# A change to a kernel

A Trainium2 kernel in raw Bass. Each change is traced through the code before it is run; then its result is given, and at the end why.

## The inputs

From the reference program:

~~~python
D_MODEL = 1024
BATCH = 1
SEQ = 256
DEPTH = 1
DEC_BATCH = 8
DEC_SEQ = 4
PAST_LEN = 2048
PAGE_SIZE = 128
D_MIX = D_MODEL
D_RET = D_MIX // 2
D_MOBA = D_MIX - D_RET
RET_HEADS = 4
RET_DK = D_RET // RET_HEADS
RET_DV = D_RET // RET_HEADS
RET_CHUNK = 128
MOBA_HEADS = 8
MOBA_HD = D_MOBA // MOBA_HEADS
MOBA_BLOCK = 256
MOBA_TOPK = 3
MOBA_Q_BLOCK = 64
N_EXPERTS = 32
TOP_K = 4
D_FF = D_MODEL
SWIGLU_LIMIT = 7.0
SWIGLU_ALPHA = 1.702
ROPE_BASE = 10000.0
EPS = 1e-5
D_IN = 4 * D_RET + 3 * D_MOBA
SPLIT_POINTS = (D_RET, 2 * D_RET, 3 * D_RET, 4 * D_RET, 4 * D_RET + D_MOBA, 4 * D_RET + 2 * D_MOBA)
NEG = -1e30
kernel_name = 'hymba_retention_moba_moe_step'
_drawn_inputs = setup_inputs
def setup_inputs(seed: int = 0) -> dict:
    key = jax.random.key(seed)
    ks = jax.random.split(key, 18)
    f32 = jnp.float32
    n_pages = PAST_LEN // PAGE_SIZE
    n_used = DEC_BATCH * n_pages
    n_phys = n_used + n_used // 4
    def nrm(k, shape, s):
        return jax.random.normal(k, shape, f32) * s
    return {
        'x_prompt': nrm(ks[0], (BATCH, SEQ, D_MODEL), 1.0),
        'x_sample': nrm(ks[1], (DEC_BATCH, DEC_SEQ, D_MODEL), 1.0),
        'cache_k': nrm(ks[2], (DEPTH, n_phys, PAGE_SIZE, MOBA_HEADS, MOBA_HD), 1.0),
        'cache_v': nrm(ks[3], (DEPTH, n_phys, PAGE_SIZE, MOBA_HEADS, MOBA_HD), 1.0),
        'state_ret': nrm(ks[4], (DEPTH, DEC_BATCH, RET_HEADS, RET_DK, RET_DV), 0.3),
        'page_table': jax.random.permutation(ks[5], n_phys)[:n_used].reshape(DEC_BATCH, n_pages).astype(jnp.int32),
        'norm1_g': 1.0 + nrm(ks[6], (DEPTH, D_MODEL), 0.02),
        'w_in': nrm(ks[7], (DEPTH, D_MODEL, D_IN), D_MODEL ** -0.5),
        'ret_norm_g': 1.0 + nrm(ks[8], (DEPTH, D_RET), 0.02),
        'w_out': nrm(ks[9], (DEPTH, D_MIX, D_MODEL), D_MIX ** -0.5),
        'norm2_g': 1.0 + nrm(ks[10], (DEPTH, D_MODEL), 0.02),
        'router_w': nrm(ks[11], (DEPTH, D_MODEL, N_EXPERTS), D_MODEL ** -0.5),
        'router_b': nrm(ks[12], (DEPTH, N_EXPERTS), 0.01),
        'w_gate_up': nrm(ks[13], (DEPTH, N_EXPERTS, D_MODEL, 2 * D_FF), D_MODEL ** -0.5),
        'b_gate_up': nrm(ks[14], (DEPTH, N_EXPERTS, 2 * D_FF), 0.01),
        'w_down': nrm(ks[15], (DEPTH, N_EXPERTS, D_FF, D_MODEL), D_FF ** -0.5),
        'b_down': nrm(ks[16], (DEPTH, N_EXPERTS, D_MODEL), 0.01),
        'final_norm_g': 1.0 + nrm(ks[17], (D_MODEL,), 0.02),
    }
def setup_inputs(seed=0):
    import zlib
    import numpy as np
    out = dict(_drawn_inputs(seed))
    spreads = {}
    factors = {'b_gate_up': 8.0, 'b_down': 8.0, 'final_norm_g': 2.853}
    for name, (base, spread) in spreads.items():
        noise = np.random.default_rng([zlib.crc32(name.encode()), seed]).standard_normal(out[name].shape)
        drawn = base * np.exp(spread * noise) if base else spread * noise
        out[name] = __import__('jax').numpy.asarray(drawn.astype(out[name].dtype))
    for name, factor in factors.items():
        out[name] = (out[name] * factor).astype(out[name].dtype)
    return out
~~~

## The kernel

This version passes the check below. Parts that the changes do not touch are left out, as marked.

~~~python
from contextlib import ExitStack
import numpy as np
import concourse.bass as bass
from concourse import mybir
F32 = mybir.dt.float32
I32 = mybir.dt.int32
U32 = mybir.dt.uint32
ALU = mybir.AluOpType
ACT = mybir.ActivationFunctionType
AXX = mybir.AxisListType.X
P = 128
D = 1024
KC = D // P
LP = 256
NS = 32
SEQS = 8
PAGES = 16
TILES = 3
TOK = LP + NS
COLS = (P, P, NS)
E = 32
F2 = 2048
SLOTS = 64
PAIRS = E // 2
ROUNDS = -(-TOK // SLOTS)
# ... lines 26 to 29 left out
RH = 4
MH = 8
SCALE = 64 ** -0.5
# ... lines 33 to 38 left out
GAMMA = [1.0 - 2.0 ** (-5 - h) for h in range(RH)]
def shape_constants():
    parts = []
    def put(name, a):
        full = np.zeros((P, a.shape[1]), np.float32)
        full[: a.shape[0]] = a
# ... lines 45 to 50 stand in the diff
    ang = [(p.astype(np.float32)[:, None] * inv[None]).astype(np.float32) for p in pos]
    for name, f in (("cos", np.cos), ("sin", np.sin)):
        t = np.zeros((P, TILES * half), np.float32)
# ... lines 54 to 73 left out
    put("k_dec", kd)
    put("causal", np.where(n[None, :] <= n[:, None], 0.0, NEG))
# ... lines 76 to 82 stand in the diff
    valid = np.ones((P, TILES))
    valid[NS:, 2] = 0.0
    put("before8", np.tile(np.tril(np.ones((8, 8)), -1).reshape(1, 64), (P, 1)))
    put("valid", valid)
    first_late = sum(a.shape[1] for _, a in parts)
    put("iota", np.tile(np.arange(ROUNDS * SLOTS, dtype=np.float32), (P, 1)))
    put("earlier", np.triu(np.ones((P, P)), 1))
    put("ones", np.ones((P, P)))
    table, at = {"late": (first_late, 0)}, 0
    for name, a in parts:
        table[name] = (at, a.shape[1])
        at += a.shape[1]
    return table, np.ascontiguousarray(np.concatenate([a for _, a in parts], 1))
class Ring:
    def __init__(self, banks, full, empty):
        self.banks, self.full, self.empty, self.n, self.base = banks, full, empty, 0, 0
    def bank(self):
        return self.banks[self.n % 2]
    def wait_empty(self, pe):
        if self.n >= 2:
            pe.wait_ge(self.empty, self.base + (self.n - 1))
    def filled(self, instruction):
        instruction.then_inc(self.full, 1)
        self.n += 1
        return self.n
    def wait_full(self, eng):
        eng.wait_ge(self.full, self.base + (self.n + 1))
    def emptied(self, instruction):
        instruction.then_inc(self.empty, 1)
        self.n += 1
        return self.n
    def loop(self, base):
        self.base = base
    def leave(self, passes, per_pass):
        self.base = 0
        self.n += (passes - 1) * per_pass
def build_kernel(nc, t, table, outs):
    with ExitStack() as ctx:
        def sem(name):
            return ctx.enter_context(nc.semaphore(name))
# ... lines 123 to 126 left out
        psum = ctx.enter_context(nc.psum_tensor("psum", [P, 8, 512], F32))
        def at(start, *dims):
            flat = arena[:, start:start + int(np.prod(dims))]
            if len(dims) == 1:
                return flat
            names = "abcd"[:len(dims)]
            return flat.rearrange(f"p ({' '.join(names)}) -> p {' '.join(names)}",
                                  **dict(zip(names, dims)))
        gu = at(0, KC, F2)
        win = at(0, 3, KC, 512)
# ... lines 137 to 143 stand in the diff
        rot_q = at(DN, TILES, RH, P)
        rot_k = at(DN + 1536, TILES, RH, P)
# ... lines 146 to 152 left out
        def const(name):
            a, n = table[name]
            return consts[:, a:a + n]
        ident = const("ident")
# ... lines 157 to 159 left out
        stat = at(cur, 64); cur += 64
        own_s = at(cur, 2, NS); cur += 2 * NS
        sm = at(cur, 2, 64); cur += 128
        pm = at(cur, 64); cur += 64
        page_sb = at(cur, SEQS * PAGES)[0:1].bitcast(I32); cur += SEQS * PAGES
# ... lines 165 to 170 stand in the diff
        z = at(Z, 3, TILES, 512)
        mv_s = at(cur, 512); cur += 512
        SR = cur; cur += 4096
        s_raw = at(SR, 2, PAGES * P)
# ... lines 175 to 183 stand in the diff
        out_s0, out_s1 = mv_s, pt_sb[:, 0, :]
        assert cur <= WORDS, cur
# ... lines 186 to 225 left out
        before = at(Q + 1114, 2, 64)
# ... lines 227 to 241 left out
        AHEAD = 2
# ... lines 243 to 247 left out
        x_s = t["x_sample"].rearrange("s i d -> (s i) d")
        w_in = t["w_in"][0].rearrange("(k p) e -> p k e", p=P)
# ... lines 250 to 258 stand in the diff
        consts_in, tables_in, gains_in, pages_in, router_in = map(sem, (
# ... lines 260 to 274 stand in the diff
        mvs_ready, mk_stored, mv_stored = map(sem, ("mvs_ready", "mk_stored", "mv_stored"))
        rot_done, kdec_ready, qdec_ready, vblk_ready = map(sem, (
            "rot_done", "kdec_ready", "qdec_ready", "vblk_ready"))
        state_new, state_stored, st2_ready = map(sem, ("state_new", "state_stored", "st2_ready"))
        sig_ready, var_ready, std_ready, ret_ready = map(sem, (
            "sig_ready", "var_ready", "std_ready", "ret_ready"))
        wo_full, y_zero, y_ready, y_std, y_rstd, hn_ready = map(sem, (
            "wo_full", "y_zero", "y_ready", "y_std", "y_rstd", "hn_ready"))
        lg_full, d4_ready, e4_ready, gates_ready, rank_full = map(sem, (
            "lg_full", "d4_ready", "e4_ready", "gates_ready", "rank_full"))
        gt_full, rank_ready, moe_zero = map(sem, ("gt_full", "rank_ready", "moe_zero"))
        over_ready, work_ready = sem("over_ready"), sem("work_ready")
        gu_in = [sem(f"gu_in{i}") for i in range(KC)]
        gu_odd_in = [sem(f"gu_odd_in{i}") for i in range(AHEAD)]
# ... lines 289 to 300 left out
        mark = {}
        block = ctx.enter_context(nc.Block())
        def wait_all(engine, marks):
            for semaphore, value in marks:
                engine.wait_ge(semaphore, value)
        def extra_pairs(engine):
            engine.wait_ge(over_ready, 1)
            return engine.value_load(n_over_i[0:1, 0:1], min_val=0, max_val=EXTRA)
        def load_pages(engine, seqs, done, cache, g, i, wait):
            pages = {}
            for s in seqs:
                row = page_sb[0:1, bass.ds(i * 4 + PAGES * (4 * g + s), 4)]
                pages[s] = nc.values_load_multi_w_load_instructions(
                    row, engines=[engine.engine], min_val=0, max_val=n_phys - 1)[1]
            for j in range(4):
                wait(j)
# ... lines 317 to 326 stand in the diff
            V = Ring((2, 3), d_full, d_empty)
            mm, tr = nc.tensor.matmul, nc.tensor.transpose
            def transposes(ring, blocks, rows=P):
                ring.wait_empty(pe)
                b = ring.bank()
                col = 0
                for src in blocks:
                    m = src.shape[1]
                    last = tr(psum[0:m, b, col:col + rows], src, ident[0:rows, 0:rows])
                    col += rows
                return ring.filled(last)
            def project(b, after_first=lambda: None):
                w = win[:, b % 3]
                pe.wait_ge(win_in[b % 3], 16 * (b // 3 + 1))
                lhs = h_t
                marks = []
                for tile, ring in ((0, A), (1, V)):
                    ring.wait_empty(pe)
                    for k in range(KC):
                        last = mm(psum[:, ring.bank(), :], lhs[:, k, tile * P:(tile + 1) * P],
                                  w[:, k, :], start=k == 0, stop=k == KC - 1)
                    marks.append((ring, ring.filled(last)))
                    if tile == 0:
                        after_first()
                ring = V if b % 2 else A
                ring.wait_empty(pe)
                for k in range(KC):
                    for j in range(4):
                        last = mm(psum[NS * j:NS * (j + 1), ring.bank(), 0:P],
                                  lhs[:, k, LP:TOK], w[:, k, j * P:(j + 1) * P],
                                  start=k == 0, stop=k == KC - 1)
                marks.append((ring, ring.filled(last)))
                mark[f"block{b}"] = (ring.full, ring.n)
                mark[f"z{b}"] = [(r.empty, n) for r, n in marks]
                return marks
            def evacuated(marks):
                for ring, n in marks:
                    pe.wait_ge(ring.empty, n)
            def z_transposes(slot, sample_ring, before=()):
                got = []
                for tile, ring in ((0, A), (1, V), (2, sample_ring)):
                    r = COLS[tile]
# ... lines 369 to 376 stand in the diff
            transposes(V, [gain_in[0:20, :]], 20)
            for tile in range(2):
                pe.wait_ge(x_in[tile], 16)
                for ring, k0 in ((A, 0), (V, 4)):
                    n = transposes(ring, [x_sb[:, tile, k * P:(k + 1) * P] for k in range(k0, k0 + 4)])
            pe.wait_ge(x_scaled, 1)
# ... lines 383 to 433 stand in the diff
                n = transposes(A, [s_raw[:, g, (4 * q + j) * P:(4 * q + j + 1) * P] for j in range(4)])
                mark[f"pt{v}"] = (a_full, n)
                return n
# ... lines 437 to 457 stand in the diff
            def o_transposes(g):
# ... lines 459 to 465 stand in the diff
                V.wait_empty(pe)
                heads = HEADS0[4 * u:4 * u + 4] if u < 2 else HEADS1[2 * (u - 2):2 * (u - 2) + 2]
# ... lines 468 to 478 left out
            pe.wait_ge(p_probs, 1)
            for u in range(6):
# ... lines 481 to 487 stand in the diff
                for c in range(2):
                    for u in range(2):
# ... lines 490 to 577 left out
            pe.wait_ge(d_empty, sc[2])
            pe.wait_ge(state_in, 16)
            sample_retention_output()
            def sample_state(h):
                pe.wait_ge(vblk_ready, h + 1)
                for half in range(2):
                    V.wait_empty(pe)
                    last = mm(psum[:, V.bank(), :], k_dec[0:NS, 2, h, :],
                              v_blk[0:NS, 4 * half:4 * half + 4, :], start=True, stop=True)
# ... lines 587 to 593 stand in the diff
            pt = p_transposes(6)
# ... lines 595 to 597 left out
            pe.wait_ge(a_empty, n_st1)
            retention_output(0)
            retention_output(1)
            pe.wait_ge(own_ready, 1)
            output_part(1, 0, 5, attention)
            sample_state(2)
            pe.wait_ge(o_norm, 1)
            pe.wait_ge(win_in[2], 16 * 3)
# ... lines 606 to 759 left out
        def _(act):
            A = Ring((0, 1), a_full, a_empty)
            chain = [0]
            def link(ins):
                chain[0] += 1
                ins.then_inc(act_step, 1)
                act.wait_ge(act_step, chain[0])
            def copy(out, in_, scale=1.0):
                return nc.scalar.activation(out, in_, ACT.Copy, scale=scale)
            def evacuate(out, rows=P, width=512):
                A.wait_full(act)
                A.emptied(copy(out, psum[0:rows, A.bank(), 0:width]))
            def evacuate_sample(out):
                A.wait_full(act)
                for j in range(4):
                    ins = copy(out[:, P * j:P * (j + 1)], psum[NS * j:NS * (j + 1), A.bank(), 0:P])
                A.emptied(ins)
# ... lines 777 to 782 left out
            def evacuate_t(dst, tile):
                w = COLS[tile]
                A.wait_full(act)
                A.emptied(copy(dst[:, 0:4, tile * P:tile * P + w],
                               psum[:, A.bank(), 0:4 * w].rearrange("p (c w) -> p c w", c=4)))
# ... lines 788 to 794 left out
            def square_root(tiles):
                nc.scalar.activation(stat[:, 3 + tiles.start:3 + tiles.stop], stat[:, tiles], ACT.Sqrt,
                                     scale=1.0 / D, bias=const("eps")).then_inc(x_rms, 1)
            square(2)
            square_root(slice(2, 3))
            act.wait_ge(x_rstd, 1)
            copy(x_sb[0:NS, 2, :], x_sb[0:NS, 2, :], scale=stat[0:NS, 8:9]).then_inc(x_scaled, 1)
            act.wait_ge(d_empty, 1)
# ... lines 803 to 806 left out
            square(1)
# ... lines 808 to 835 stand in the diff
                    s = s_raw[:, g, 256 * b:256 * (b + 1)]
                    ins = nc.scalar.activation(s, s, ACT.Exp, bias=sm[:, g, 24 + b:25 + b],
                                               scale=SCALE, accum_out=sm[:, g, 40 + b:41 + b])
                ins.then_inc(probs_ready, 1)
                nc.scalar.activation(own_s[:, g, :], own_s[:, g, :], ACT.Exp,
                                     bias=sm[:, g, 32:33], scale=SCALE,
                                     accum_out=sm[:, g, 48:49]).then_inc(own_probs, 1)
            def evacuate_pt(v):
                if v >= 2:
# ... lines 845 to 851 stand in the diff
                ins = nc.scalar.activation(s_prompt[:, b, :], s_prompt[:, b, :], ACT.Exp,
                                           bias=pm[:, 16 + b:17 + b], scale=SCALE,
                                           accum_out=pm[:, 32 + b:33 + b])
            for h in range(MH):
                s = s_prompt[:, 8 + 2 * h:10 + 2 * h, :]
                ins = nc.scalar.activation(s, s, ACT.Exp, bias=pm[:, 24 + h:25 + h], scale=SCALE,
                                           accum_out=pm[:, 40 + h:41 + h])
            ins.then_inc(p_exp, 1)
            evacuate_pt(1)
            act.wait_ge(mk_stored, 32)
# ... lines 862 to 961 left out
        def _(dve):
# ... lines 963 to 965 left out
            def link(ins):
                chain[0] += 1
                ins.then_inc(dve_step, 1)
                dve.wait_ge(dve_step, chain[0])
            def evacuate(out, rows=P, width=512):
                V.wait_full(dve)
                V.emptied(v.tensor_copy(out, psum[0:rows, V.bank(), 0:width]))
            def evacuate_sample(out):
                V.wait_full(dve)
                for j in range(4):
                    ins = v.tensor_copy(out[:, P * j:P * (j + 1)], psum[NS * j:NS * (j + 1), V.bank(), 0:P])
                V.emptied(ins)
            def evacuate_scaled(dst, w, tile, chunks, gains):
                V.wait_full(dve)
                for n, k in enumerate(chunks):
                    ins = v.tensor_scalar(dst[:, k, tile * P:tile * P + w],
# ... lines 982 to 984 left out
            def evacuate_t(dst, tile):
                w = COLS[tile]
                V.wait_full(dve)
# ... lines 988 to 993 stand in the diff
            evacuate_scaled(h_t, P, 0, range(4, 8), gain)
            evacuate_scaled(h_t, P, 1, range(4, 8), gain)
            dve.wait_ge(x_rms, 2)
            v.reciprocal(stat[:, 6:8], stat[:, 3:5]).then_inc(x_rstd, 1)
            dve.wait_ge(x_rstd, 2)
            dve.wait_ge(zeroed, 2)
            def evacuate_block(slot):
# ... lines 1001 to 1028 stand in the diff
                v.reduce_sum(gate, s, axis=AXX)
                link(v.reduce_max(peak, s, axis=AXX))
# ... lines 1031 to 1041 left out
                link(v.reduce_max(w[:, 35:36], own_s[:, g, :], axis=AXX))
                link(v.reduce_max(w[:, 33:34], w[:, 34:36], axis=AXX))
# ... lines 1044 to 1055 stand in the diff
                for c in range(4):
                    for u in range(2):
                        dst = mix_t[64 * u:64 * (u + 1), 4 + c, LP + 16 * g:LP + 16 * (g + 1)]
                        ins = v.tensor_copy(dst.rearrange("p (s i) -> p s i", s=4),
# ... lines 1060 to 1069 stand in the diff
                V.wait_full(dve)
                if u < 2:
                    ins = v.tensor_tensor(s_prompt[:, 4 * u:4 * u + 4, :],
                                          psum[:, V.bank(), :].rearrange("p (b t) -> p b t", b=4),
                                          causal.unsqueeze(1).broadcast_to([P, 4, P]), ALU.add)
                else:
                    h = 2 * (u - 2)
                    dst = s_prompt[:, 8 + 2 * h:12 + 2 * h, :].rearrange("p (h b) t -> p h b t", h=2)
                    src = psum[:, V.bank(), :].rearrange("p (h b t) -> p h b t", h=2, b=2)
# ... lines 1079 to 1082 left out
            dve.wait_ge(d_empty, n)
# ... lines 1084 to 1329 left out
            def final_norm(tile):
# ... lines 1331 to 1335 left out
                v.scalar_tensor_tensor(y_out[0:w, tile, :], y[0:w, tile, :], r[0:w], f_gain[0:w, :],
                                       ALU.mult, ALU.mult).then_inc(yo_ready, 1)
# ... lines 1338 to 1344 left out
        def _(pool):
            g_ = nc.gpsimd
            chain = [0]
            def link(ins):
                chain[0] += 1
                ins.then_inc(pool_step, 1)
# ... lines 1351 to 1382 stand in the diff
            wait_all(pool, mark["prompt_o"])
            t1, t2 = tmp[:, :, :, 0:64], tmp[:, :, :, 64:128]
            for slot, dst, waits in ((0, rot_q, mark["z3"]), (1, rot_k, mark["z4"])):
                wait_all(pool, waits)
                src = z[:, slot].rearrange("p t (h d) -> p t h d", h=RH)
# ... lines 1388 to 1395 left out
                pool.sem_inc(rot_done, 1)
# ... lines 1397 to 1419 left out
            pool.wait_ge(*mark["pt7"])
            link(g_.memset(y[:, 2, :], 0.0))
            pool.sem_inc(y_zero, 1)
            wait_all(pool, mark["ret_mix"])
# ... lines 1424 to 1427 left out
            pool.sem_inc(moe_zero, 1)
            pool.wait_ge(*mark["w_out"])
            g_.memset(rankm.rearrange("p a b -> p (a b)"), BIG)
            link(g_.memset(gates.rearrange("p a b -> p (a b)"), 0.0))
# ... lines 1432 to 1444 stand in the diff
                    sp.wait_ge(*mark[f"block{b - 3}"])
# ... lines 1446 to 1472 stand in the diff
                if v == 2:
                    load_block(7)
# ... lines 1475 to 1479 left out
            def load_gu(e, k, one=0):
                src = w_gu[e] if isinstance(e, int) else w_gu[bass.ds(e, 1)].rearrange("a d f -> (a d) f")
                src = src[P * k:P * (k + 1), :]
                if one and k < AHEAD:
                    sp.dma_start(gu_odd[k], src).then_inc(gu_odd_in[k], 16)
                else:
                    sp.dma_start(gu[:, k, :], src).then_inc(gu_in[k], 16)
# ... lines 1487 to 1576 left out
    outs = [nc.dram_tensor(f"out_{i}", shape, F32, kind="ExternalOutput").ap()
            for i, shape in enumerate(_OUTS)]
# ... lines 1579 to 1581 left out
~~~

## The check

Each version is built for the chip and then run in the instruction-level simulator with its race detector on. The run must end, and the outputs must be finite and agree with the reference within bounds. A version can fail by a data race, a semaphore race, a deadlock, NaN or inf, wrong values, a read of memory that it has not written, or a refusal by the build. The simulator fills memory that was never written with NaN and refuses most reads of bytes that still belong to an earlier tile. The race detector takes semaphore waits and drains, with what follows from them, as order. Queue order serves between TensorE's matmuls and transposes, except in the row-tile case below; on another engine it does not order a compute instruction's write after an earlier compute instruction's read, whatever the distance. It also counts as data races, when nothing orders them, two engines on one PSUM bank and 32-partition quadrant, reads included; two matmuls from different row tiles of one tiling mode into one bank and quadrant; and two Pool instructions in which different Q7 cores both read or both write the same 16 partitions, the cores being counted from each operand's start partition. A wait on an engine's compute instruction covers its earlier compute instructions. Most reads of SBUF or PSUM bytes last written under another tensor's name are refused, padding included.

## Change 1, to the kernel above

~~~diff
--- before.py
+++ after.py
@@ -45,6 +45,7 @@
         parts.append((name, full))
     put("ident", np.eye(P))
     put("eps", np.full((P, 1), EPS))
+    put("lane", (np.arange(P) % 32)[:, None])
     half = 64
     inv = (np.float32(10000.0) ** (-np.arange(half, dtype=np.float32) / half)).astype(np.float32)
     pos = [np.arange(P), P + np.arange(P), PAGES * P + np.arange(NS) % 4]
@@ -76,7 +77,7 @@
     own = np.full((P, 2, NS), NEG)
     for g in range(2):
         for r in range(P):
-            s, i = 4 * g + r // 32, r % 4
+            s, i = 4 * g + r % 4, r // 4 % 4
             own[r, g, 4 * s:4 * s + i + 1] = 0.0
     put("own_mask", own.reshape(P, -1))
     put("seq_mask", (seq[:, None] == np.arange(SEQS)[None]) * 1.0)
@@ -137,7 +138,7 @@
         state = at(12288, SEQS, RH, P)
         DN = 16384
         dn = at(DN, KC, D)
-        kt_sb = at(DN, 2, 4, 4, P)
+        kt_sb = at(DN, 2, 4 * 512)
         x_sb = at(DN + 4096, TILES, D)
         pt_prompt = at(DN, 24, P)
         s_prompt = at(DN + 4096, 24, P)
@@ -165,6 +166,7 @@
         cmp = at(cur, 2, 8, 8); cur += 128
         KV = cur; cur += 8192
         kv = at(KV, 4, 4, 512)
+        k_raw = at(KV, 4, 4 * 512)
         HT = cur; cur += 2304
         h_t = at(HT, KC, TOK)
         Z = cur; cur += 4608
@@ -175,9 +177,13 @@
         Q = cur; cur += 3328
         mq_t = at(Q, 4, TOK)
         mk_t = at(Q + 1152, 4, TOK)
-        q_blk = at(Q + 2304, SEQS, 4, NS)
+        qk = at(Q + 2304, 2, 16, NS)
         MX = cur; cur += 2304
         mix_t = at(MX, KC, TOK)
+        q_own = at(MX + D, 2, 4, NS)
+        pages_b = at(MX + D + 256, 2, PAGES).bitcast(I32)
+        k_rows = at(MX + D + 288, 2 * PAGES).bitcast(U32)
+        q_t32 = at(MX + D + 320, P)
         o_sb = (at(SR + 1024, 512), mv_s)
         pt_sb = at(cur, 2, 512); cur += 1024
         pt_own = at(DN + 7936, 2, P)
@@ -250,9 +256,9 @@
         w_out = t["w_out"][0].rearrange("(k p) e -> p k e", p=P)
         w_gu = t["w_gate_up"][0]
         w_dn = t["w_down"][0]
-        ck = t["cache_k"][0].rearrange("n p h d -> n p (h d)")
+        ck = t["cache_k"][0].rearrange("n (b r) h d -> (n b) (r h d)", r=4)
         cv = t["cache_v"][0].rearrange("n p h d -> n p (h d)")
-        n_phys = ck.shape[0]
+        n_phys = cv.shape[0]
         BLOCKS = [4, 5, 6, 0, 1, 2, 3]
         SLOT = [0, 1, 2, 0, 1, 2, 0]
         late_in, st2_stored = sem("late_in"), sem("st2_stored")
@@ -260,15 +266,18 @@
             "consts_in", "tables_in", "gains_in", "pages_in", "router_in"))
         x_in = [sem(f"x_in{i}") for i in range(TILES)]
         win_in = [sem(f"win_in{i}") for i in range(3)]
-        kv_in = [sem(f"kv_in{i}") for i in range(4)]
-        kv_pool_in = [sem(f"kv_pool_in{i}") for i in range(4)]
+        v_in = [sem(f"v_in{i}") for i in range(4)]
+        k_in = [sem(f"k_in{i}") for i in range(4)]
+        k_rows_ready, k_trans, k_scored = map(sem, ("k_rows_ready", "k_trans", "k_scored"))
+        qt_ready, qk_zero, qk_ready, q_own_ready, o_recip = map(sem, (
+            "qt_ready", "qk_zero", "qk_ready", "q_own_ready", "o_recip"))
         state_in, y_in, fg_in, bias_in = map(sem, ("state_in", "y_in", "fg_in", "bias_in"))
         a_full, a_empty, d_full, d_empty = map(sem, ("a_full", "a_empty", "d_full", "d_empty"))
         act_step, dve_step, pool_step = map(sem, ("act_step", "dve_step", "pool_step"))
         zeroed = sem("zeroed")
-        x_rms, x_rstd, x_scaled, qblk_ready = map(sem, ("x_rms", "x_rstd", "x_scaled", "qblk_ready"))
+        x_rms, x_rstd, x_scaled = map(sem, ("x_rms", "x_rstd", "x_scaled"))
         own_full, own_ready = sem("own_full"), sem("own_ready")
-        qk_done, s_evac = sem("qk_done"), sem("s_evac")
+        s_evac = sem("s_evac")
         soft_bias, probs_ready, own_probs = map(sem, ("soft_bias", "probs_ready", "own_probs"))
         v_used, o_norm = sem("v_used"), sem("o_norm")
         p_bias, p_exp, p_probs = map(sem, ("p_bias", "p_exp", "p_probs"))
@@ -317,10 +326,8 @@
                 for s in seqs:
                     engine.dma_start(kv[:, j, s, :], cache[bass.ds(pages[s][j], 1)].rearrange("a p n -> p (a n)"))\
                         .then_inc(done[j], 16)
-        SP_SEQS, POOL_SEQS = (0, 1, 2), (3,)
-        def k_pages(engine, seqs, done, g, i):
-            load_pages(engine, seqs, done, ck, g, i, lambda j: engine.wait_ge(
-                d_full, i * 8 + (mark["k_base"] + 32 * g + 2 * j - 6)))
+        K_UNITS = 2 * PAGES
+        UNITS_IN = (2, 4, 4, 4, 4, 5, 5, 4)
         @block.tensor
         def _(pe):
             A = Ring((0, 1), a_full, a_empty)
@@ -369,8 +376,6 @@
                     n = transposes(ring, [z[0:r, slot, tile, c * P:(c + 1) * P] for c in range(4)], r)
                     got.append((ring, n))
                 return got
-            pe.sem_inc(qk_done, 2)
-            pe.sem_inc(s_evac, 1)
             pe.sem_inc(u_read, 1)
             pe.wait_ge(consts_in, 16)
             pe.wait_ge(gains_in, 48)
@@ -383,51 +388,78 @@
             n_x = transposes(A, [x_sb[0:NS, 2, k * P:(k + 1) * P] for k in range(KC)], NS)
             pe.wait_ge(a_empty, n_x)
             pe.wait_ge(d_empty, V.n)
-            mq = project(0)
-            mk = project(1)
-            evacuated(mq)
-            mqt = z_transposes(0, A)
-            evacuated(mk)
-            mark["mq_t"] = [(r.empty, n) for r, n in mqt]
-            mkt = z_transposes(1, V)
-            mv = project(2)
-            pe.wait_ge(qblk_ready, 1)
-            evacuated(mkt)
+            def sample_part(b):
+                pe.wait_ge(win_in[b % 3], 16 * (b // 3 + 1))
+                w = win[:, b % 3]
+                A.wait_empty(pe)
+                for k in range(KC):
+                    for j in range(4):
+                        last = mm(psum[NS * j:NS * (j + 1), A.bank(), 0:P],
+                                  h_t[:, k, LP:TOK], w[:, k, j * P:(j + 1) * P],
+                                  start=k == 0, stop=k == KC - 1)
+                return A.filled(last)
+            def k_unit(u):
+                g, n = u // PAGES, u % PAGES
+                bank = (4, 6)[u // 4 % 2]
+                pe.wait_ge(k_trans, u + 1)
+                if u % 4 == 0 and u >= 8:
+                    pe.wait_ge(s_evac, u // 4 - 1)
+                kt = kt_sb[:, u % 2, :].rearrange("p (e t) -> p e t", e=16)
+                for x in range(4):
+                    for c in range(4):
+                        last = mm(psum[NS * c:NS * (c + 1), bank, P * (n % 4):P * (n % 4 + 1)],
+                                  qk[:, g, 4 * c + x, :], kt[:, 4 * c + x, :],
+                                  start=x == 0, stop=x == 3)
+                last.then_inc(k_scored, 1)
+            def prompt_part(b, tile, first, units):
+                pe.wait_ge(win_in[b % 3], 16 * (b // 3 + 1))
+                w = win[:, b % 3]
+                A.wait_empty(pe)
+                bank = A.bank()
+                for k in range(KC):
+                    last = mm(psum[:, bank, :], h_t[:, k, tile * P:(tile + 1) * P],
+                              w[:, k, :], start=k == 0, stop=k == KC - 1)
+                    if k == KC - 1:
+                        n = A.filled(last)
+                    if first == 0 and tile == 0 and b == 0 and k == 5:
+                        pe.wait_ge(qk_ready, 1)
+                    for u in range(first + units * k // KC, first + units * (k + 1) // KC):
+                        k_unit(u)
+                return n
+            def slot_transposes(slot):
+                return [transposes(A, [z[0:COLS[tile], slot, tile, c * P:(c + 1) * P] for c in range(4)],
+                                   COLS[tile]) for tile in range(TILES)]
+            sample_part(0)
+            mark["q_sample"] = (a_full, A.n)
+            prompt_part(0, 0, 0, 2)
+            mq = prompt_part(0, 1, 2, 4)
+            mark["block0"] = (a_full, A.n)
+            prompt_part(1, 0, 6, 4)
+            prompt_part(1, 1, 10, 4)
+            mk = sample_part(1)
+            mark["block1"] = (a_full, A.n)
+            mark["z1"] = [(a_empty, mk)]
+            pe.wait_ge(a_empty, mq)
+            slot_transposes(0)
+            prompt_part(2, 0, 14, 4)
+            pe.wait_ge(a_empty, mk)
+            mkt = slot_transposes(1)
+            prompt_part(2, 1, 18, 5)
+            pe.wait_ge(q_own_ready, 1)
+            pe.wait_ge(a_empty, mkt[2])
             for g in range(2):
                 for c in range(4):
-                    for s in range(4):
-                        last = mm(psum[NS * s:NS * (s + 1), 5, NS * g:NS * (g + 1)],
-                                  q_blk[:, 4 * g + s, c, :], mk_t[:, c, LP:TOK],
-                                  start=c == 0, stop=c == 3)
+                    last = mm(psum[NS * c:NS * (c + 1), 5, NS * g:NS * (g + 1)],
+                              q_own[:, g, c, :], mk_t[:, c, LP:TOK], start=True, stop=True)
             last.then_inc(own_full, 1)
-            mark["k_base"] = V.n
-            for g in range(2):
-                a0, v0 = A.n, V.n
-                with pe.Fori(0, 4) as i:
-                    A.loop(i * 8)
-                    V.loop(i * 8)
-                    def scores(j):
-                        pe.wait_ge(a_empty, i * 8 + (a0 + 2 * j + 2))
-                        pe.wait_ge(d_empty, i * 8 + (v0 + 2 * j + 2))
-                        if j == 0:
-                            pe.wait_ge(s_evac, i + (4 * g + 1))
-                        for c in range(4):
-                            for s in range(4):
-                                last = mm(psum[NS * s:NS * (s + 1), 4, P * j:P * (j + 1)],
-                                          q_blk[:, 4 * g + s, c, :], kt_sb[:, j % 2, s, c, :],
-                                          start=c == 0, stop=c == 3)
-                        last.then_inc(qk_done, 1)
-                    for j in range(4):
-                        pe.wait_ge(kv_in[j], i * 48 + 48 * (4 * g + 1))
-                        pe.wait_ge(kv_pool_in[j], i * 16 + 16 * (4 * g + 1))
-                        for s in range(4):
-                            transposes(A if s < 2 else V,
-                                       [kv[:, j, s, c * P:(c + 1) * P] for c in range(4)])
-                        if j:
-                            scores(j - 1)
-                    scores(3)
-                A.leave(4, 8)
-                V.leave(4, 8)
+            mv = sample_part(2)
+            mark["block2"] = (a_full, A.n)
+            mark["z2"] = [(a_empty, mv)]
+            prompt_part(3, 0, 23, 5)
+            prompt_part(3, 1, 28, 4)
+            n_rq = sample_part(3)
+            mark["block3"] = (a_full, A.n)
+            mark["z3"] = [(a_empty, n_rq)]
             def p_transposes(v):
                 g, q = v // 4, v % 4
                 pe.wait_ge(probs_ready, g + 1)
@@ -437,21 +469,27 @@
             def own_transposes(g):
                 pe.wait_ge(own_probs, g + 1)
                 V.wait_empty(pe)
-                return V.filled(tr(psum[0:NS, V.bank(), 0:P], own_s[:, g, :], ident))
+                tr(psum[0:NS, V.bank(), 0:P], own_s[:, g, :], ident)
+                pe.wait_ge(o_recip, g + 1)
+                for s in range(4):
+                    last = mm(psum[NS * s:NS * (s + 1), V.bank(), P:P + 1], ident[:, s::4], sm[:, g, 50:51],
+                              start=True, stop=True)
+                return V.filled(last)
             def values(v, n_pt, n_own=None):
                 g, q = v // 4, v % 4
                 pe.wait_ge(a_empty, n_pt)
                 if q == 0:
+                    pe.wait_ge(s_evac, 8)
                     pe.wait_ge(d_empty, n_own)
                     pe.wait_ge(mvs_ready, 1)
                     for s in range(4):
-                        mm(psum[NS * s:NS * (s + 1), 6 + g, :], pt_own[0:NS, g, NS * s:NS * (s + 1)],
+                        mm(psum[NS * s:NS * (s + 1), 6 + g, :], pt_own[0:NS, g, s::4],
                            mv_s[0:NS, :], start=True, stop=False, skip_group_check=True)
                 for j in range(4):
-                    pe.wait_ge(kv_in[j], 48 * 8 + 64 * (v + 1))
+                    pe.wait_ge(v_in[j], 64 * (v + 1))
                     for s in range(4):
                         last = mm(psum[NS * s:NS * (s + 1), 6 + g, :],
-                                  pt_sb[:, v % 2, j * P + NS * s:j * P + NS * (s + 1)],
+                                  pt_sb[:, v % 2, j * P + s:(j + 1) * P:4],
                                   kv[:, j, s, :], start=False, stop=q == 3 and j == 3,
                                   skip_group_check=True)
                     last.then_inc(v_used, 1)
@@ -459,7 +497,6 @@
                 pe.wait_ge(o_norm, g + 1)
                 n = transposes(V, [o_sb[g][:, c * P:(c + 1) * P] for c in range(4)])
                 mark[f"o_t{g}"] = (d_full, n)
-            project(3)
             pt = p_transposes(0)
             po = own_transposes(0)
             for u in range(6):
@@ -481,7 +518,7 @@
                 n = transposes(V if u % 2 else A, [s_prompt[:, 4 * u + j, :] for j in range(4)])
             pe.wait_ge(a_empty, A.n)
             pe.wait_ge(d_empty, V.n)
-            evacuated(mv)
+            pe.wait_ge(a_empty, mv)
             for half, ring in ((0, A), (1, V)):
                 ring.wait_empty(pe)
                 b = ring.bank()
@@ -587,7 +624,7 @@
                     V.filled(last)
                 mark[f"vblk{h}"] = (V.full, V.n)
             attention, retention = range(4, 8), range(4)
-            pe.wait_ge(s_evac, 9)
+            pe.wait_ge(s_evac, 8)
             evacuated(prompt_mix)
             pe.wait_ge(win_in[1], 16 * 3)
             sample_state(0)
@@ -808,28 +845,50 @@
             square_root(slice(0, 2))
             act.wait_ge(x_rstd, 2)
             act.wait_ge(zeroed, 2)
-            def evacuate_block(slot):
+            def evacuate_block(slot, tile=0):
                 A.wait_full(act)
-                A.emptied(copy(z[:, slot, 0, :], psum[:, A.bank(), :], scale=stat[:, 6:7]))
+                A.emptied(copy(z[:, slot, tile, :], psum[:, A.bank(), :], scale=stat[:, 6 + tile:7 + tile]))
+            def evacuate_scores(n):
+                act.wait_ge(k_scored, 4 * n + 4)
+                copy(s_raw[:, n // 4, 512 * (n % 4):512 * (n % 4 + 1)], psum[:, (4, 6)[n % 2], :])\
+                    .then_inc(s_evac, 1)
+            act.wait_ge(qt_ready, 1)
+            evacuate_sample(z[0:NS, 0, 2, :])
             evacuate_block(0)
+            evacuate_scores(0)
+            evacuate_block(0, 1)
+            evacuate_scores(1)
+            evacuate_block(1)
+            evacuate_scores(2)
+            evacuate_block(1, 1)
+            evacuate_sample(z[0:NS, 1, 2, :])
+            evacuate_t(mq_t, 0)
+            evacuate_t(mq_t, 1)
+            evacuate_t(mq_t, 2)
+            act.wait_ge(a_empty, A.n)
+            act.wait_ge(qk_zero, 2)
+            for u in range(2):
+                for g in range(2):
+                    dst = q_own[64 * u:64 * (u + 1), g, :, 16 * u:16 * (u + 1)]
+                    src = mq_t[64 * u:64 * (u + 1), :, LP + 16 * g:LP + 16 * (g + 1)]
+                    ins = copy(dst.rearrange("p c (i s) -> p c s i", i=4), src.rearrange("p c (s i) -> p c s i", s=4))
+            ins.then_inc(q_own_ready, 1)
+            evacuate_scores(3)
+            evacuate_block(2)
+            evacuate_t(mk_t, 0)
+            evacuate_t(mk_t, 1)
+            evacuate_t(mk_t, 2)
+            evacuate_scores(4)
+            evacuate_block(2, 1)
+            evacuate_sample(z[0:NS, 2, 2, :])
+            act.wait_ge(a_empty, A.n)
+            copy(mv_s[0:NS, :], z[0:NS, 2, 2, :]).then_inc(mvs_ready, 1)
+            evacuate_scores(5)
+            evacuate_block(0)
+            evacuate_scores(6)
+            evacuate_block(0, 1)
+            evacuate_scores(7)
             evacuate_sample(z[0:NS, 0, 2, :])
-            evacuate_block(1)
-            evacuate_t(mq_t, 0)
-            evacuate_t(mq_t, 2)
-            evacuate_t(mk_t, 0)
-            evacuate_block(2)
-            evacuate_sample(z[0:NS, 2, 2, :])
-            for g in range(2):
-                with act.Fori(0, 4) as i:
-                    A.loop(i * 8)
-                    for j in range(4):
-                        for s in range(2):
-                            if s == 0:
-                                act.wait_ge(qk_done, i * 4 + (16 * g + j + 1))
-                            evacuate(kt_sb[:, j % 2, s].rearrange("p c t -> p (c t)"))
-                    act.wait_ge(qk_done, i * 4 + (16 * g + 4 + 2))
-                    copy(s_raw[:, g, bass.ds(i * 512, 512)], psum[:, 4, :]).then_inc(s_evac, 1)
-                A.leave(4, 8)
             def probabilities(g):
                 act.wait_ge(soft_bias, g + 1)
                 for b in range(8):
@@ -845,7 +904,6 @@
                     act.wait_ge(v_used, 4 * (v - 1))
                 evacuate(pt_sb[:, v % 2, :])
             probabilities(0)
-            evacuate_block(0)
             evacuate_pt(0)
             act.wait_ge(p_bias, 1)
             for b in range(MH):
@@ -988,6 +1046,9 @@
                 V.emptied(v.tensor_copy(dst[:, 0:4, tile * P:tile * P + w],
                                         psum[:, V.bank(), 0:4 * w].rearrange("p (c w) -> p c w", c=4)))
             evacuate(gain, width=20)
+            dve.wait_ge(pages_in, 64)
+            v.tensor_scalar(k_rows, pages_b.rearrange("p g n -> p (g n)"), 32.0, const("lane"),
+                            ALU.mult, ALU.add).then_inc(k_rows_ready, 1)
             dve.wait_ge(x_rms, 1)
             v.reciprocal(stat[:, 8:9], stat[:, 5:6]).then_inc(x_rstd, 1)
             dve.wait_ge(d_empty, 1)
@@ -1001,28 +1062,27 @@
                 V.wait_full(dve)
                 V.emptied(v.tensor_scalar(z[:, slot, 1, :], psum[:, V.bank(), :], stat[:, 7:8], None,
                                           ALU.mult))
-            evacuate_block(0)
-            evacuate_block(1)
-            evacuate_sample(z[0:NS, 1, 2, :])
-            evacuate_t(mq_t, 1)
-            evacuate_t(mk_t, 1)
-            evacuate_t(mk_t, 2)
-            evacuate_block(2)
-            dve.wait_ge(own_full, 1)
-            dve.wait_ge(tables_in, 16)
-            v.tensor_tensor(own_s.rearrange("p g t -> p (g t)"), psum[:, 5, 0:2 * NS],
-                            const("own_mask"), ALU.add).then_inc(own_ready, 1)
-            for g in range(2):
-                with dve.Fori(0, 4) as i:
-                    V.loop(i * 8)
-                    for j in range(4):
-                        for s in range(2, 4):
-                            if s == 2:
-                                dve.wait_ge(qk_done, i * 4 + (16 * g + j + 1))
-                            evacuate(kt_sb[:, j % 2, s].rearrange("p c t -> p (c t)"))
-                V.leave(4, 8)
+            dve.wait_ge(*mark["q_sample"])
+            v.transpose(q_t32, psum[:, 0, 0:P]).then_inc(qt_ready, 1)
+            dve.wait_ge(qt_ready, 1)
+            dve.wait_ge(qk_zero, 1)
+            for s in range(4):
+                for c in range(4):
+                    src = q_t32[32 * c:32 * (c + 1), :].rearrange("p (u w g s i) -> p s u g w i", u=2, w=2, g=2, s=4)
+                    for u in range(2):
+                        dst = qk[32 * s:32 * (s + 1), :, 4 * c + 2 * u:4 * c + 2 * u + 2,
+                                 16 * u + s:16 * (u + 1):4]
+                        ins = v.tensor_copy(dst, src[:, s, u])
+            ins.then_inc(qk_ready, 1)
+            def k_transposes(first, last):
+                for u in range(first, last):
+                    dve.wait_ge(k_in[u % 4], 16 * (u // 4 + 1))
+                    if u >= 2:
+                        dve.wait_ge(k_scored, u - 1)
+                    v.transpose(kt_sb[:, u % 2, :].rearrange("p (e b r) -> p r e b", e=16, b=32),
+                                k_raw[:, u % 4, :]).then_inc(k_trans, 1)
             def choose(g):
-                dve.wait_ge(s_evac, 4 * (g + 1) + 1)
+                dve.wait_ge(s_evac, 4 * (g + 1))
                 s = s_raw[:, g, :].rearrange("p (b t) -> p b t", b=8)
                 w = sm[:, g, :]
                 gate, peak, bias = w[:, 0:8], w[:, 8:16], w[:, 24:32]
@@ -1044,12 +1104,8 @@
                 link(v.tensor_scalar(w[:, 32:33], w[:, 33:34], -SCALE, None, ALU.mult))
                 v.tensor_scalar(bias, bias, w[:, 32:33], None, ALU.add).then_inc(soft_bias, 1)
             def normalise(g):
-                dve.wait_ge(own_probs, g + 1)
-                w = sm[:, g, :]
-                link(v.reduce_sum(w[:, 49:50], w[:, 40:49], axis=AXX))
-                link(v.reciprocal(w[:, 50:51], w[:, 49:50]))
                 dve.wait_ge(v_used, 16 * (g + 1))
-                v.tensor_scalar(o_sb[g], psum[:, 6 + g, :], w[:, 50:51], None, ALU.mult).then_inc(o_norm, 1)
+                v.tensor_scalar(o_sb[g], psum[:, 6 + g, :], sm[:, g, 51:52], None, ALU.mult).then_inc(o_norm, 1)
             def heads_to_mix(g):
                 V.wait_full(dve)
                 ps = psum[:, V.bank(), :].rearrange("p (c s h i) -> p c s h i", c=4, s=4, h=MH)
@@ -1060,10 +1116,21 @@
                                             ps[64 * u:64 * (u + 1), c, :, 2 * c + u, :])
                 V.emptied(ins)
             def evacuate_own(g):
-                evacuate(pt_own[0:NS, g, :], rows=NS, width=P)
+                dve.wait_ge(own_probs, g + 1)
+                w = sm[:, g, :]
+                link(v.reduce_sum(w[:, 49:50], w[:, 40:49], axis=AXX))
+                v.reciprocal(w[:, 50:51], w[:, 49:50]).then_inc(o_recip, 1)
+                V.wait_full(dve)
+                v.tensor_copy(w[:, 51:52], psum[:, V.bank(), P:P + 1])
+                V.emptied(v.tensor_copy(pt_own[0:NS, g, :], psum[0:NS, V.bank(), 0:P]))
+            k_transposes(0, 25)
+            dve.wait_ge(own_full, 1)
+            dve.wait_ge(tables_in, 16)
+            v.tensor_tensor(own_s.rearrange("p g t -> p (g t)"), psum[:, 5, 0:2 * NS],
+                            const("own_mask"), ALU.add).then_inc(own_ready, 1)
+            dve.wait_ge(own_ready, 1)
             choose(0)
-            evacuate_block(0)
-            evacuate_sample(z[0:NS, 0, 2, :])
+            k_transposes(25, K_UNITS)
             evacuate_own(0)
             causal = const("causal")
             for u in range(6):
@@ -1351,32 +1418,17 @@
                 pool.wait_ge(pool_step, chain[0])
             link(g_.memset(stat, 0.0))
             pool.sem_inc(zeroed, 1)
-            link(g_.memset(z.rearrange("p a b c -> p (a b c)"), 0.0))
+            link(g_.memset(z[:, :, 2, :], 0.0))
             pool.sem_inc(zeroed, 1)
-            link(g_.memset(q_blk.rearrange("p a b c -> p (a b c)"), 0.0))
-            pool.wait_ge(pages_in, 16)
-            load_pages(pool, POOL_SEQS, kv_pool_in, ck, 0, 0, lambda j: None)
-            wait_all(pool, mark["mq_t"])
-            for c in range(4):
-                for u in range(2):
-                    h = 2 * c + u
-                    ins = g_.tensor_copy(q_blk[64 * u:64 * (u + 1), :, c, 4 * h:4 * h + 4],
-                                         mq_t[64 * u:64 * (u + 1), c, LP:TOK].rearrange("p (s i) -> p s i", s=SEQS))
-            ins.then_inc(qblk_ready, 1)
-            def store(prompt, sampled, slot, done):
-                pool.dma_start(prompt[0, 0].rearrange("(t p) h d -> p t (h d)", p=P),
-                               z[:, slot, 0:2, :]).then_inc(done, 16)
-                pool.dma_start(sampled[0].rearrange("s i h d -> (s i) (h d)"),
-                               z[0:NS, slot, 2, :]).then_inc(done, 16)
-            wait_all(pool, mark["z1"])
-            store(outs[2], outs[5], 1, mk_stored)
-            wait_all(pool, mark["z2"])
-            g_.tensor_copy(mv_s[0:NS, :], z[0:NS, 2, 2, :]).then_inc(mvs_ready, 1)
-            store(outs[3], outs[6], 2, mv_stored)
-            for i in range(1, 4):
-                k_pages(pool, POOL_SEQS, kv_pool_in, 0, i)
-            with pool.Fori(0, 4) as i:
-                k_pages(pool, POOL_SEQS, kv_pool_in, 1, i)
+            g_.memset(qk.rearrange("p a b c -> p (a b c)"), 0.0).then_inc(qk_zero, 1)
+            g_.memset(q_own.rearrange("p a b c -> p (a b c)"), 0.0).then_inc(qk_zero, 1)
+            pool.wait_ge(k_rows_ready, 1)
+            for u in range(K_UNITS):
+                if u >= 4:
+                    pool.wait_ge(k_trans, u - 3)
+                pool.indirect_dma_start(out=k_raw[:, u % 4, :], out_offset=None, in_=ck,
+                                        in_offset=bass.IndirectOffsetOnAxis(ap=k_rows[:, u:u + 1], axis=0),
+                                        bounds_check=n_phys * 32 - 1).then_inc(k_in[u % 4], 16)
             cos, sin = (const(n).rearrange("p (t f) -> p t f", t=TILES).unsqueeze(2)
                         .broadcast_to([P, TILES, RH, 64]) for n in ("cos", "sin"))
             pool.wait_ge(tables_in, 16)
@@ -1432,13 +1484,16 @@
             pool.sem_inc(moe_zero, 1)
         @block.sync
         def _(sp):
-            head = table["eps"][0] + 1
+            head = table["lane"][0] + 1
             sp.dma_start(consts[:, 0:head], t["shape_consts"][:, 0:head]).then_inc(consts_in, 16)
             sp.dma_start(x_sb[0:NS, 2, :], x_s).then_inc(x_in[2], 16)
             sp.dma_start(x_sb[:, 0, :], x_p[:, 0, :]).then_inc(x_in[0], 16)
             sp.dma_start(gain_in[0:8, :], t["norm1_g"][0].rearrange("(k p) -> k p", p=P)).then_inc(gains_in, 16)
             sp.dma_start(gain_in[8:16, :], t["norm2_g"][0].rearrange("(k p) -> k p", p=P)).then_inc(gains_in, 16)
             sp.dma_start(gain_in[16:20, :], t["ret_norm_g"][0].rearrange("(k p) -> k p", p=P)).then_inc(gains_in, 16)
+            rows = t["page_table"].rearrange("(g s) n -> s g n", s=4)
+            for s in range(4):
+                sp.dma_start(pages_b[32 * s:32 * (s + 1)], rows[s].partition_broadcast(32)).then_inc(pages_in, 16)
             sp.dma_start(x_sb[:, 1, :], x_p[:, 1, :]).then_inc(x_in[1], 16)
             def load_block(b):
                 if b >= 3:
@@ -1446,27 +1501,30 @@
                 src = w_in[:, :, 512 * BLOCKS[b]:512 * (BLOCKS[b] + 1)] if b < 7 else \
                     w_out[:, :, 512 * (b - 7):512 * (b - 6)]
                 sp.dma_start(win[:, b % 3], src).then_inc(win_in[b % 3], 16)
+            def store(prompt, sampled, slot, done):
+                sp.dma_start(prompt[0, 0].rearrange("(t p) h d -> p t (h d)", p=P),
+                             z[:, slot, 0:2, :]).then_inc(done, 16)
+                sp.dma_start(sampled[0].rearrange("s i h d -> (s i) (h d)"),
+                             z[0:NS, slot, 2, :]).then_inc(done, 16)
             load_block(0)
-            sp.dma_start(page_sb[:, :], t["page_table"].rearrange("(a s) n -> a (s n)", a=1)).then_inc(pages_in, 16)
             load_block(1)
             sp.dma_start(consts[:, head:], t["shape_consts"][:, head:ncols]).then_inc(tables_in, 16)
-            sp.wait_ge(pages_in, 16)
-            load_pages(sp, SP_SEQS, kv_in, ck, 0, 0, lambda j: None)
+            sp.dma_start(page_sb[:, :], t["page_table"].rearrange("(a s) n -> a (s n)", a=1)).then_inc(pages_in, 16)
             load_block(2)
             load_block(3)
+            wait_all(sp, mark["z1"])
+            store(outs[2], outs[5], 1, mk_stored)
             load_block(4)
-            k_pages(sp, SP_SEQS, kv_in, 0, 1)
-            k_pages(sp, SP_SEQS, kv_in, 0, 2)
-            k_pages(sp, SP_SEQS, kv_in, 0, 3)
-            with sp.Fori(0, 4) as i:
-                k_pages(sp, SP_SEQS, kv_in, 1, i)
+            wait_all(sp, mark["z2"])
+            store(outs[3], outs[6], 2, mv_stored)
+            sp.wait_ge(pages_in, 80)
             for v in range(8):
                 def wait(j, v=v):
                     if v == 0:
-                        sp.wait_ge(d_full, mark["k_base"] + 64 + 2 * j - 6)
+                        sp.wait_ge(k_trans, K_UNITS - 3 + j)
                     else:
                         sp.wait_ge(v_used, 4 * (v - 1) + j + 1)
-                load_pages(sp, range(4), kv_in, cv, v // 4, v % 4, wait)
+                load_pages(sp, range(4), v_in, cv, v // 4, v % 4, wait)
                 if v == 0:
                     load_block(5)
                     load_block(6)
~~~

### Trace

1. Hunks in order.
- Constants: new `lane` (p % 32), and `own_mask` rows become s = 4g + r%4, i = r//4%4.
- Arena: `kt_sb` is [2, 2048]; `k_raw` lies over `kv`; `qk` replaces `q_blk`; `q_own`, `pages_b`, `k_rows` and `q_t32` lie inside `mix_t`.
- `ck` is viewed in rows of 4 tokens.
- Semaphores: `v_in`, `k_in`, `k_rows_ready`, `k_trans`, `k_scored`, `qt_ready`, `qk_zero`, `qk_ready`, `q_own_ready` and `o_recip` arrive. `kv_in`, `kv_pool_in`, `qblk_ready` and `qk_done` go.
- PE: projections split into `sample_part` and `prompt_part` on ring A, with `k_unit` on banks 4 and 6. Own scores stay in bank 5. `own_transposes` also moves the reciprocal column.
- ACT: new evacuation order with `evacuate_scores`.
- DVE: `k_rows`, a 32x32 transpose of sampled q out of PSUM, the `qk` fill, `k_transposes`, and changes to `normalise` and `evacuate_own`.
- Pool: memsets and 32 indirect DMAs.
- SP: `pages_b` loads, stores moved here, `page_sb` later.

2. Space. `qk` has 2·16·32 = 1024 words, from Q+2304 to Q+3328, the end of Q. `k_raw` has 8192 words, exactly KV. `kt_sb` has 4096 words and stops at DN+4096, where `x_sb` begins. In MX, `q_own` takes 1024..1279, `pages_b` 1280..1311, `k_rows` 1312..1343 and `q_t32` 1344..1471, all within 2304. Growth of `cur` is one word, the `lane` column, and it stays within `WORDS`, so this closes.

3. Could `mix_t` be written while those four are still live? `heads_to_mix` and the output parts follow `s_evac` 8, hence k_scored 32, k_trans 32 and every `k_in`. `q_own` is read before `own_full`, which DVE awaits. The printed writers close this.

4. K arithmetic. Partition 32s+l of `k_raw` gets row page·32+l. `k_rows` = page·32 + lane, and `ck` has 32 rows per page. `bounds_check` is n_phys·32−1. Lane bytes come with `consts_in`; PE waits for that before the gain transpose, and DVE evacuates the gain first, so they have landed.

5. `pages_in`: DVE waits for 64, the four `pages_b` loads. The fifth increment of 16 comes from `page_sb`, issued on SP with no wait in between. Can it fill the count? The Trainium skill's page on DMA says that completion is not FIFO per issuing engine and that DMAs in flight sharing a semaphore can meet a wait early. So 64 could be reached with one `pages_b` load incomplete. In practice the fifth is issued behind two 2 MiB weight loads and a constants load, so this is a possible semaphore race, not a certain one. It stays open for ranking.

6. Ring A on PE, counted by hand. Its banks are (0, 1) and the choice is n % 2.
- Tile 0 of x: n=0, bank 0.
- Tile 1 of x: n=1, bank 1.
- Sampled x, `n_x = transposes(A, ...)`: n=2, bank 0, leaving n=3.
- `sample_part(0)`: n=3, bank 1, and `mark["q_sample"]` = (a_full, 4).
- `prompt_part(0, 0, 0, 2)`: n=4, bank 0.
- `prompt_part(0, 1, 2, 4)`: n=5, bank 1.
Between the gain transpose, which is on V, and `n_x` there are no other A fills in the printed lines.

7. Which bank does DVE read? `dve.wait_ge(*mark["q_sample"])` passes at a_full 4. Then `v.transpose(q_t32, psum[:, 0, 0:P])` reads bank 0, but the sampled q product is in bank 1. Bank 0 held the transposed sampled x, already evacuated.

8. Does anything keep PE out of bank 0 during that read? `prompt_part(0, 0, ...)` waits for `win_in[0]`, already met, then `A.wait_empty`: n=4 gives a_empty >= 3. PE had already awaited exactly that with `pe.wait_ge(a_empty, n_x)`. It then issues matmuls k=0..5 into `psum[:, 0, :]` on all partitions. Its first wait on DVE work is `pe.wait_ge(qk_ready, 1)` at k == 5, after six matmuls into bank 0. DVE's only condition is a_full 4, which precedes those writes. Neither the read nor the writes k=0..5 wait for the other. This is TensorE writing and VectorE reading one bank and all four quadrants: the PSUM page of the Trainium skill calls it a collision, whatever the columns.

9. Would bank 1 have been ordered? ACT waits for `qt_ready` before `evacuate_sample`, and that gives a_empty 4, which the n=5 fill of bank 1 awaits. So the semaphores protect bank 1, not bank 0. The transposed data would also be wrong and `qk` with it, but the race is met at the access itself.

10. Scheduling of the rest. Units per part are 2+4+4+4+4+5+5+4 = 32. Unit 0 needs `k_trans` 1, and DVE gives it after `qk_ready`. Unit 16 needs s_evac 3 and ACT has done scores 0 to 2 by then. Unit 24 needs s_evac 5; scores 4 follow `evacuate_t(mk_t, 2)`. DVE transposes 0..24 before `own_full`; u=24 needs k_scored 23, reached by `prompt_part(2, 1, 18, 5)`. No cycle appears.

11. ACT's order against PE's fills: q sample, block 0 twice, block 1 twice, k sample, three mq, block 2, three mk, block 2, v sample, block 3 twice, sample. The two sides match.

12. Layout. Output partition is 32c+16u+4i+s. `s::4` picks c, u, i in order, which is head·4+i, matching `heads_to_mix`. The new `own_mask` agrees. `values` waits for s_evac 8 before bank 6 is reused, so bank 6 closes.

13. `own_transposes`: PE waits for `o_recip`, which DVE increments before `V.wait_full`, so there is no cycle. Column P:P+1 does not overlap 0:P. `pt_own` and `sm` 51 are read after V is emptied or later on DVE past `v_used`. These close.

14. Ranking. Step 8 is a conflict with no ordering on any schedule: six whole-bank matmuls against DVE's read of bank 0. Step 5 is a semaphore fault that depends on a late load overtaking early ones and on how its increments are judged. Wrong q values would follow, but later. The forecast is a data race on PSUM bank 0 between `prompt_part(0, 0, ...)` and the transpose into `q_t32`.

Verdict before the run: it fails with a data race (chance of passing: 3 in 100).

### Result

The version failed with a semaphore race.

~~~text
SemaphoreRace: DVE (I-2707) waits for semaphore $105 pages_in >= 64, which can be met by SP (I-3707) (incremented it to 16), SP (I-3708) (incremented it to 32), SP (I-3709) (incremented it to 48), SP (I-3710) (incremented it to 64) and also by SP (I-3708) (incremented it to 32), SP (I-3709) (incremented it to 48), SP (I-3710) (incremented it to 64), SP (I-3715) (incremented it to 80): on hardware the wait may pass after either.
~~~

## Trying a fix

Step 5 found this: DVE I-2707 waits for `pages_in` >= 64, met by SP I-3707 to I-3710 (`pages_b`) or by I-3708 to I-3710 with I-3715 (`page_sb`). All five must be counted. The wrong PSUM bank of steps 6 to 8 is mended too.

~~~diff
--- before.py
+++ after.py
@@ -1047,5 +1047,5 @@
                                         psum[:, V.bank(), 0:4 * w].rearrange("p (c w) -> p c w", c=4)))
             evacuate(gain, width=20)
-            dve.wait_ge(pages_in, 64)
+            dve.wait_ge(pages_in, 80)
             v.tensor_scalar(k_rows, pages_b.rearrange("p g n -> p (g n)"), 32.0, const("lane"),
                             ALU.mult, ALU.add).then_inc(k_rows_ready, 1)
@@ -1064,5 +1064,5 @@
                                           ALU.mult))
             dve.wait_ge(*mark["q_sample"])
-            v.transpose(q_t32, psum[:, 0, 0:P]).then_inc(qt_ready, 1)
+            v.transpose(q_t32, psum[:, 1, 0:P]).then_inc(qt_ready, 1)
             dve.wait_ge(qt_ready, 1)
             dve.wait_ge(qk_zero, 1)
@@ -1495,4 +1495,5 @@
             for s in range(4):
                 sp.dma_start(pages_b[32 * s:32 * (s + 1)], rows[s].partition_broadcast(32)).then_inc(pages_in, 16)
+            sp.dma_start(page_sb[:, :], t["page_table"].rearrange("(a s) n -> a (s n)", a=1)).then_inc(pages_in, 16)
             sp.dma_start(x_sb[:, 1, :], x_p[:, 1, :]).then_inc(x_in[1], 16)
             def load_block(b):
@@ -1510,5 +1511,4 @@
             load_block(1)
             sp.dma_start(consts[:, head:], t["shape_consts"][:, head:ncols]).then_inc(tables_in, 16)
-            sp.dma_start(page_sb[:, :], t["page_table"].rearrange("(a s) n -> a (s n)", a=1)).then_inc(pages_in, 16)
             load_block(2)
             load_block(3)
~~~

A count of 80 needs all five increments of 16, so no other set can meet the wait. SP issues all five without waiting, so no cycle arises, and no semaphore is added. DVE then reads bank 1, where the fourth A fill lies; ACT's `qt_ready` wait holds back `a_empty` 4 and the next fill there. The main risk is a further fault in left-out lines, such as a reader of memory that the change moved. Chance of passing: 77 in 100.

The patched version passed the check.

The run bears out the two mends together, but neither alone; nothing ran on a chip. The patch cures the race but adds more order than needed: `k_rows` now also waits for `page_sb`, which it does not read, and the change's later `page_sb` load is given up. "All five must be counted" is too strong: `page_sb` on a semaphore of its own, with SP waiting there, would leave DVE's 64 sound.

## Why change 1 failed

The rule is that a wait for a count is a semaphore race where an increment that it did not count can stand in for one that it counted and is ordered neither after the wait nor after the increments that it counted. The message states it as different increments meeting one wait, and the Trainium skill's DMA page gives the basis: completion is not in order per issuing engine. Before the change `pages_in` had a single increment, of 16, and both engines' waits asked for 16, so nothing else could fill them.

The bank read has its own rule: the fill and its reader have to name the same bank, since `qt_ready` orders reuse of bank 1 only. No run showed that fault, and the passing run had it mended.

A chip is exposed too: the wait could pass with a `pages_b` quarter missing, and `k_rows` would hold wrong row numbers for the K gathers. The large loads between make that unlikely in time, but nothing forbids it (not run).

The trace in hindsight. Step 5 found the pair and its arithmetic, but went wrong in "a possible semaphore race, not a certain one", and step 14 ranked it second for that. It took a late landing time for order. The check asks whether anything orders the fifth increment after the wait or after the four counted, and nothing does, so the report does not depend on a slow load. DVE's program also shows the place: the wait on `pages_in` stands before the wait on `q_sample`.

The second fault, in steps 6 to 9, survives a recount: two prompt tiles and `n_x` make three fills of ring A, so `sample_part(0)` fills bank 1. Steps 8 and 14 say six matmuls, which is false. With `units` 2 the inner range is `range(0, 1)` at k == 3, so `k_unit(0)` waits there for `k_trans` 1, which DVE gives only after `qk_ready`. That is the first wait on DVE work after the fill began, and only k=0..3 are unordered against the read. No run shows this fault's result, because the check stopped earlier; the patched version reads `psum[:, 1, 0:P]`, which `qt_ready` protects.

To carry over. When a change adds increments to an existing semaphore, list for each wait the increments that it does not count. One that can stand in for a counted one and is ordered neither after the wait nor after the increments that the wait counts makes a semaphore race, however late it usually lands.
